# A change to a kernel

A Trainium2 kernel in raw Bass. Each change is traced through the code before it is run; then its result is given, and at the end why.

## The inputs

From the reference program:

~~~python
D_MODEL = 1024
BATCH = 1
SEQ = 256
DEPTH = 1
HEAD_DIM = 64
N_FOX_HEADS = 8
N_DSA_HEADS = 8
N_IDX_HEADS = 4
IDX_DIM = 64
TOPK_MAX = 256
Q_BLOCK = 128
N_BUCKETS = 32
MAX_DISTANCE = 128
D_FF = 4 * D_MODEL
EPS = 1e-6
FOX_W = N_FOX_HEADS * HEAD_DIM
DSA_W = N_DSA_HEADS * HEAD_DIM
SPLIT_SIZES = [
    FOX_W, FOX_W, FOX_W,
    N_FOX_HEADS,
    DSA_W, DSA_W, DSA_W,
    N_IDX_HEADS * IDX_DIM,
    IDX_DIM,
    N_IDX_HEADS,
    D_MODEL, D_MODEL,
]
D_IN = int(sum(SPLIT_SIZES))
SPLIT_POINTS = [int(v) for v in np.cumsum(SPLIT_SIZES)[:-1]]
DEPTH_2 = 2
N_MIXERS = 3
D_FF_2 = 2816
LN_EPS = 1e-5
DEEPNORM_ALPHA = (2 * DEPTH_2) ** 0.25
DEEPNORM_BETA = (8 * DEPTH_2) ** -0.25
A_HEADS = 8
A_HEAD_DIM = D_MODEL // A_HEADS
MOBA_BLOCK = 256
MOBA_TOPK = 3
MOBA_Q_CHUNK = 32
REL_BUCKETS = 32
REL_MAX_EXACT = REL_BUCKETS // 2
REL_MAX_DIST = 128
POOL_WINDOWS = (2, 4, 8, 16)
POOL_GROUP = D_MODEL // len(POOL_WINDOWS)
C_HEADS = 4
C_HEAD_DIM = D_MODEL // C_HEADS
def setup_inputs(seed=0):
    out = dict(first_inputs(seed))
    for name, value in second_inputs(seed + 1).items():
        if name != "x":
            out[name + "_2"] = value
    return out
def setup_inputs(seed=0):
    import zlib
    import numpy as np
    out = dict(_drawn_inputs(seed))
    spreads = {}
    factors = {'g_norm1': 4.212,
     'b_forget': 6.509,
     'g_norm2': 4.159,
     'g_final': 8.031,
     'rel_bias_2': 5.203}
    for name, (base, spread) in spreads.items():
        noise = np.random.default_rng([zlib.crc32(name.encode()), seed]).standard_normal(out[name].shape)
        drawn = base * np.exp(spread * noise) if base else spread * noise
        out[name] = __import__('jax').numpy.asarray(drawn.astype(out[name].dtype))
    for name, factor in factors.items():
        out[name] = (out[name] * factor).astype(out[name].dtype)
    return out
~~~

## The kernel

This version passes the check below. Parts that the changes do not touch are left out, as marked.

~~~python
from contextlib import ExitStack
import numpy as np
import concourse.bass as bass
from concourse import mybir
P = 128
TOK = 2
D = 1024
KT = D // P
HALF = 512
F32 = mybir.dt.float32
F32R = mybir.dt.float32r
ALU = mybir.AluOpType
ACT = mybir.ActivationFunctionType
AX = mybir.AxisListType
FOX = 512
DSA = 512
NF = 8
DH = 64
NI = 4
TOPK = 64
D_IN = 3 * FOX + NF + 3 * DSA + NI * DH + DH + NI + 2 * D
OFF_F = 3 * FOX
OFF_D = OFF_F + NF
OFF_I = OFF_D + 3 * DSA
N_I = NI * DH + DH + NI
OFF_G = OFF_I + N_I
MISC = N_I + NF
DFF = 4 * D
DFF2 = 2816
GC = 256
NB = 32
MH = 8
ALPHA = 4 ** 0.25
EPS = 1e-6
LN_EPS = 1e-5
MASKED = -1e30
TAKEN = -3e38
WINDOWS = (2, 4, 8, 16)
MODULATION = (2, 0, 1, 0, 3, 3, 3, 3, 3, 3, 3)
PIECES = sum(MODULATION)
CONSTANTS = 8
REV = 384
TABW = 256
def weight_units():
    units = []
    def add(name, kind, width, kts):
        units.append((name, kind, width, kts))
# ... lines 48 to 56 left out
    for part in range(2):
# ... lines 58 to 61 left out
    def ffn(f):
        for c in range(8):
            add(("gu", f, c), "wide", HALF, KT)
        for g in range(4):
            add(("dn", f, g), "deep", D, 4)
        for c in range(8, 11):
            add(("gu", f, c), "wide", HALF, KT)
        add(("dn", f, 4), "deep", D, 2)
        add(("dn", f, 5), "deep", D, 4)
# ... lines 71 to 84 left out
UNITS = weight_units()
UNIT = {u[0]: i for i, u in enumerate(UNITS)}
def psum_turns():
    keys = [("tab", 0)]
    def chain(n):
        keys.extend((n, t, h) for t in range(TOK) for h in range(2))
# ... lines 91 to 101 left out
    def ffn(f):
        keys.extend(("gu", f, c, t) for c in range(11) for t in range(TOK))
        chain(("f", f))
# ... lines 105 to 116 left out
TURN = psum_turns()
PLAIN = {"tab", "ada", "qi", "qd", "F", "kd", "qf", "kf", "moba"}
BY_SCALAR = {"qi", "qd", "kd", "qf", "kf", "moba"}
def counts(chosen):
    n, out = 0, {}
    for k in TURN:
        if chosen(k):
            n += 1
            out[k] = n
    return out
SPLIT_NO = counts(lambda k: k[0] not in PLAIN)
TMP_S = counts(lambda k: k[0] in BY_SCALAR)
TMP_V = counts(lambda k: k[0] not in BY_SCALAR and k[0] not in ("tab", "ada", "F", "pool", "y", "my"))
TG_NO = counts(lambda k: k[0] in ("up", "gu"))
TG_READ = {}
# ... lines 132 to 135 left out
def key_kt(key):
    return 4 * (key[1] % 4) if key[0] == "up" else 2 * (key[2] % 8)
ITEMS = [("d", h) for h in range(NF)] + [("f", h) for h in range(NF)] + [("m", h) for h in range(MH)]
DEEP = {n: i for i, n in enumerate(["br0", "br1", "wout", "mlp", "f0", "aout", "f1", "f2", "bout", "f3"])}
CHAIN = {n: i for i, n in enumerate(["h", "c1", "c2", ("f", 0), "c3", ("f", 1), ("f", 2), "c4", ("f", 3)])}
def build(nc, t, out):
    with ExitStack() as ctx:
        def sb(name, shape, dt=F32):
            return ctx.enter_context(nc.sbuf_tensor(name, shape, dt))
        def bank(name):
            return ctx.enter_context(nc.psum_tensor(name, [P, HALF], F32))
        def sem(name):
            return ctx.enter_context(nc.semaphore(name))
        RAW = sb("RAW", [P, 2, 2048])
        WH = sb("WH", [P, 2, 4096], F32R)
        WL = sb("WL", [P, 2, 4096], F32R)
        AH = sb("AH", [P, KT, 256], F32R)
        AL = sb("AL", [P, KT, 256], F32R)
        hid_at = (nc.sbuf_base + 31) // 32 * 32
        HH = sb("HH", [P, 16, 256], F32R)
        HL = sb("HL", [P, 16, 256], F32R)
        X = sb("X", [P, TOK, D])
        Z = sb("Z", [P, TOK, D])
        ROWS = sb("ROWS", [P, 2, D])
        TAB = sb("TAB", [P, 8, TABW])
        ADA = sb("ADA", [P, 4, D])
        PIECE = sb("PIECE", [P, 2, D])
        TMP = sb("TMP", [P, 2, HALF])
        TG = sb("TG", [P, TOK, HALF])
        PR = sb("PR", [P, 2, REV])
        PT = sb("PT", [P, 2, REV])
        SELM = sb("SELM", [P, REV], F32R)
        CMR = sb("CMR", [P, TABW], F32R)
        IDR = sb("IDR", [P, P], F32R)
        IDENT = sb("IDENT", [P, P])
        TRI = sb("TRI", [P, P])
        ONES = sb("ONES", [P, P])
        CM = sb("CM", [P, TABW])
        FT = sb("FT", [NF, 256])
        FTN = sb("FTN", [NF, 256])
        REL = sb("REL", [64, 8])
        CC = sb("CC", [P, KT])
        BF = sb("BF", [P, NF])
        WI = sb("WI", [P, TOK, NI])
        LF = sb("LF", [P, TOK, 3, NF])
        LFS = sb("LFS", [P, TOK, NF])
        M8 = sb("M8", [P, 8])
        ST = sb("ST", [P, TOK, 12])
        MV = sb("MV", [P, TOK, 2])
        VAR = sb("VAR", [P, TOK])
        RS = sb("RS", [P, TOK])
        NHALF = sb("NHALF", [P, 1])
        NM = sb("NM", [P, 2, 2])
        SM = sb("SM", [P, 2, 2])
        RC = sb("RC", [P, 2, 2])
        ONEHOT = sb("ONEHOT", [NB + 1, REV])
        def over(name, shape, at):
            return nc.alloc_sbuf_tensor_at(name, shape, F32, offset=hid_at + at)
        WADA = over("WADA", [P, 4, 2 * D], 0)
        QD, KD, QF, KF = (over(n, [P, 4, 256], 4096 * i) for i, n in enumerate(("QD", "KD", "QF", "KF")))
        SIG = over("SIG", [P, TOK, 2 * D], 16384)
        QM = over("QM", [P, MH, 256], 0)
        KM = over("KM", [P, MH, 256], 8192)
        VM = over("VM", [P, TOK, D], 16384)
        YM = over("YM", [P, TOK, D], 24576)
        UU = over("UU", [P, TOK, D], 8192)
        POOLM = over("POOLM", [P, 4, TOK, 256], 24576)
        QI = PT[:, :, :].rearrange("p a b -> p (a b)")[:, 0:512].rearrange("p (a b) -> p a b", a=2)
        KI = PT[:, 1, 128:384]
        REVROW = PR[0:8, 1, :]
        VD = Z[:, :, 0:512]
        VF = Z[:, :, 512:1024]
        YA = ROWS
        REVD = nc.dram_tensor("rev_rows", [2, P, 8, REV], F32, kind="Internal").ap()
        UP = [bank(f"UP{i}") for i in range(TOK)]
        Y = [[bank(f"Y{i}{h}") for h in range(2)] for i in range(TOK)]
        TB = [bank(f"TB{i}") for i in range(2)]
        SB = Y[0]
        PTB = Y[1][0]
        OB = Y[1][1]
        IDX = [Y[0][0], Y[0][1], Y[1][0], Y[1][1]]
# ... lines 217 to 243 left out
        lf_done = sem("lf_done")
        sig_done = sem("sig_done")
        var_done = sem("var_done")
        rs_done = sem("rs_done")
        v_seq = sem("v_seq")
        s_seq = sem("s_seq")
        g_seq = sem("g_seq")
# ... lines 251 to 260 left out
        in_rows = sem("in_rows")
# ... lines 262 to 268 left out
        def taps(u, tile_end):
            _, _, width, kts = UNITS[u]
            quarter = width * kts // 4
            return 4 * u + (tile_end + quarter - 1) // quarter
# ... lines 273 to 290 left out
        def emptied(b):
            return tr_free[b % 2], b // 2 + 1
        def item_views(a):
            kind, h = ITEMS[a]
            if kind == "m":
                return (QM[:, h, :], KM[:, h, :], VM[:, :, h * P:(h + 1) * P], YM[:, :, h * P:(h + 1) * P], P)
            q, k, v = (QD, KD, VD) if kind == "d" else (QF, KF, VF)
            o = 0 if kind == "d" else 512
            rows = slice(64 * (h % 2), 64 * (h % 2) + 64)
            return (q[rows, h // 2, :], k[rows, h // 2, :], v[:, :, h * DH:(h + 1) * DH],
                    YA[:, :, o + h * DH:o + (h + 1) * DH], DH)
        @block.sync
        def _(sp):
            gu, dn = t["ffn_w_gu_2"], t["ffn_w_down_2"]
            def src(name):
                k = name[0]
                i, j = (name[1] // 2, name[1] % 2) if k in ("gu", "dn") else (0, 0)
# ... lines 308 to 375 left out
        def _(gp):
            seq = [0]
            def step(ins):
                seq[0] += 1
                ins.then_inc(g_seq, 1)
                gp.wait_ge(g_seq, seq[0])
# ... lines 382 to 397 left out
            def table(n):
                gp.wait_ge(*emptied(TURN[("tab", n)]))
                gp.dma_start(REVD[n].rearrange("c h x -> h c x"),
                             REVROW[:, :].unsqueeze(1).to_broadcast([8, P, REV])).then_inc(rev_out, 16)
                gp.wait_ge(rev_out, 16 * (n + 1))
                start = REVD[n, 0, 0, P - 1:P]
                gp.dma_start(TAB[:, :, :], bass.AP(start.tensor, start.offset, [[8 * REV - 1, P], [REV, 8], [1, TABW]])
                             ).then_inc(in_tab, 16)
            def rsqrt(n, eps):
                for tok in range(TOK):
                    gp.wait_ge(var_done, 2 * n + tok + 1)
                    step(gp.tensor_scalar(VAR[:, tok:tok + 1], VAR[:, tok:tok + 1], eps, 1.0, ALU.add, ALU.mult))
                    gp.tensor_tensor(RS[:, tok:tok + 1], VAR[:, tok:tok + 1], NHALF[:, :], ALU.pow
                                     ).then_inc(rs_done, 1)
                    gp.wait_ge(rs_done, 2 * n + tok + 1)
            rsqrt(0, EPS)
            table(0)
            gp.wait_ge(tmp_v, TMP_V[("h", 1, 1)])
            step(gp.memset(ADA[:, :, :], 0.0))
            gp.dma_start(ADA[0:1, :, :], t["b_ada"][2 * D:6 * D].rearrange("(o a n) -> o a n", o=1, a=4)
                         ).then_inc(in_bias, 16)
            wada = t["w_ada"].rearrange("(p k) n -> p k n", k=KT)
            def pieces(first, end):
                for i in range(first, end):
                    if i >= 2:
                        gp.wait_ge(piece_used, i - 1)
                    gp.dma_start(PIECE[:, i % 2, :], wada[:, i % KT, 2 * D + (i // KT) * D:3 * D + (i // KT) * D]
                                 ).then_inc(in_piece[i % 2], 16)
# ... lines 426 to 432 left out
            def rows(before, layer, j):
                gp.wait_ge(tmp_v, TMP_V[(before, 1, 1)])
                gp.dma_start(ROWS[:, 0, :], t["ln_g_2"][layer, j].partition_broadcast(P)).then_inc(in_rows, 16)
                gp.dma_start(ROWS[:, 1, :], t["ln_b_2"][layer, j].partition_broadcast(P)).then_inc(in_rows, 16)
# ... lines 437 to 447 left out
            rsqrt(6, LN_EPS / ALPHA ** 2)
            gp.wait_ge(mm_done, 2 * UNIT[("dn", 2, 5)] + 2)
            gp.dma_start(POOLM[:, :, :, :], t["pool_m"]).then_inc(in_pool, 16)
            rows(("f", 2), 1, 1)
# ... lines 452 to 455 left out
        def _(pe):
            def three(dst, ah, al, wh, wl, first, last):
                pe.matmul(dst, ah, wh, start=first, stop=False)
                pe.matmul(dst, ah, wl, start=False, stop=False)
                return pe.matmul(dst, al, wh, start=False, stop=last)
            def quarters(u, tok, end):
                if tok == 0:
                    pe.wait_ge(wl_done, taps(u, end))
            def wide(u, tok, chain=None):
                _, _, width, kts = UNITS[u]
                if u in wide_before:
# ... lines 467 to 475 left out
                mm.then_inc(mm_done, 1)
            def deep(u, tok, ah, al, k0, first, last, product):
                kts = UNITS[u][3]
                ts = slice(tok * P, (tok + 1) * P)
# ... lines 480 to 489 left out
            def bank_of(key):
                b = TURN[key]
                if b >= 2:
                    pe.wait_ge(*emptied(b - 2))
                return TB[b % 2]
            def turn(key, blocks, source):
                dst = bank_of(key)
                if key in TMP_S:
                    pe.wait_ge(tmp_s, TMP_S[key])
                elif key in TMP_V:
                    pe.wait_ge(tmp_v, TMP_V[key])
                for i in range(blocks):
                    mm = pe.transpose(dst[:, i * P:(i + 1) * P], source[:, i * P:(i + 1) * P], IDENT[:, :])
                mm.then_inc(tr_done, 1)
            def from_tmp(key, blocks):
                turn(key, blocks, TMP[:, TURN[key] % 2, :])
            def chain_turns(name, tok, buf):
                for h in range(2):
                    turn((name, tok, h), 4, buf[:, tok, h * HALF:(h + 1) * HALF])
            def ready(key):
                pe.wait_ge(*emptied(TURN[key]))
# ... lines 511 to 531 left out
            def turn_probs(a):
                pe.wait_ge(p_done, a + 1)
                if a:
                    pe.wait_ge(pt_cp, a)
                for i in range(3):
                    mm = pe.transpose(PTB[:, i * P:(i + 1) * P], PR[:, a % 2, i * P:(i + 1) * P], IDENT[:, :])
                mm.then_inc(pt_tr, 1)
            def values(a):
                _, _, v, _, dh = item_views(a)
                pe.wait_ge(pt_cp, a + 1)
                if a:
                    pe.wait_ge(y_done, a)
                pt = PT[:, a % 2, :]
                pe.matmul(OB[:, 0:dh], pt[:, 0:P], v[:, 0, :], start=True, stop=True)
                pe.matmul(OB[:, P:P + dh], pt[:, P:2 * P], v[:, 0, :], start=True, stop=False)
                pe.matmul(OB[:, P:P + dh], pt[:, 2 * P:3 * P], v[:, 1, :], start=False, stop=True
                          ).then_inc(pv_done, 1)
            def slot(a, first, end):
                if first < a <= end:
                    turn_probs(a - 1)
                if a < end:
                    score(a)
                if first < a <= end:
                    values(a - 1)
# ... lines 556 to 558 left out
            def rev_row(n):
                dst = bank_of(("tab", n))
                pe.matmul(dst[0:8, 0:REV], REL[0:NB + 1, :], ONEHOT[:, :], start=True, stop=True
                          ).then_inc(tr_done, 1)
            def ada_sum(c, col):
                dst = bank_of(("ada", c))
                pe.matmul(dst[:, :], ONES[:, :], ADA[:, col // 2, (col % 2) * HALF:(col % 2 + 1) * HALF],
                          start=True, stop=True).then_inc(tr_done, 1)
# ... lines 567 to 573 left out
            for row, h in parts:
                pe.matmul(Y[row][h][:, :], ONES[:, :], ADA[:, row, h * HALF:(h + 1) * HALF],
                          start=False, stop=True).then_inc(ada_done, 1)
            chain_turns("h", 0, Z)
            att = 0
# ... lines 579 to 636 left out
            chain_turns("c1", 0, Z)
            def up_phase(names, blocks, chain, buf, late):
                for i, (unit, key) in enumerate(names):
                    u = UNIT[unit]
                    wide(u, 0, chain)
                    if chain:
                        chain_turns(chain, 1, buf)
                    for k in late:
                        from_tmp(k, blocks)
                    wide(u, 1, chain)
                    chain = None
                    from_tmp(key + (0,), blocks)
                    late = [key + (1,)]
                return late
            def down_phase(names, blocks, late, product, first, last, need):
                for i, (unit, k0) in enumerate(names):
                    u = UNIT[unit]
                    for tok in range(TOK):
                        ready(need[i] + (tok,))
                        deep(u, tok, HH, HL, k0, first and i == 0, last and i == len(names) - 1, product)
                        if tok == 0:
                            for k in late:
                                from_tmp(k, blocks)
                            late = []
# ... lines 661 to 670 left out
            def ffn(f, chain):
                late = up_phase([(("gu", f, c), ("gu", f, c)) for c in range(8)], 2, chain, X, [])
                down_phase([(("dn", f, g), 4 * g) for g in range(4)], 2, late, f"f{f}", True, False,
                           [("gu", f, 2 * g + 1) for g in range(4)])
                late = up_phase([(("gu", f, c), ("gu", f, c)) for c in range(8, 11)], 2, None, X, [])
                down_phase([(("dn", f, 4), 0), (("dn", f, 5), 2)], 2, late, f"f{f}", False, True,
                           [("gu", f, 8), ("gu", f, 10)])
# ... lines 678 to 759 left out
        def _(act):
            seq = [0]
            def step(ins):
                seq[0] += 1
                ins.then_inc(s_seq, 1)
                act.wait_ge(s_seq, seq[0])
            def round_unit(u, quarters=range(4)):
                if u >= len(UNITS):
                    return
                _, _, width, kts = UNITS[u]
                n = width * kts // 4
                if u >= 2:
                    act.wait_ge(mm_done, 2 * (u - 2) + 2)
                for q in quarters:
                    if q % 2 == 0:
                        act.wait_ge(raw_in[q // 2], 32 * (u + 1))
                    act.copy(WH[:, u % 2, q * n:(q + 1) * n], RAW[:, q // 2, (q % 2) * n:(q % 2 + 1) * n]
                             ).then_inc(wh_done, 1)
            def high(key, dst, n):
                act.wait_ge(tr_done, TURN[key] + 1)
                act.copy(dst, TB[TURN[key] % 2][:, 0:n].rearrange("p (k n) -> p k n", n=dst.shape[2])
                         ).then_inc(th_done, 1)
            def chain_high(name, tok):
                for h in range(2):
                    high((name, tok, h), AH[:, 4 * h:4 * h + 4, tok * P:(tok + 1) * P], HALF)
            def to_tmp(key, u, tok, n):
                act.wait_ge(mm_done, 2 * u + tok + 1)
                b = TURN[key]
                act.wait_ge(tr_done, b - 1)
                act.copy(TMP[:, b % 2, 0:n], UP[tok][:, 0:n])
            def taken(key, dst, n):
                act.wait_ge(tr_done, TURN[key] + 1)
                act.copy(dst, TB[TURN[key] % 2][:, 0:n].rearrange("p (k n) -> p k n", n=P)
                         ).then_inc(tr_free[TURN[key] % 2], 1)
            def index_in(tok):
                key = ("qi", tok)
                ts = slice(tok * P, (tok + 1) * P)
                act.wait_ge(tr_done, TURN[key] + 1)
                act.copy(QI[:, :, ts], TB[TURN[key] % 2][:, 0:2 * P].rearrange("p (a n) -> p a n", a=2))
                act.copy(KI[:, ts], TB[TURN[key] % 2][:, 2 * P:3 * P]).then_inc(tr_free[TURN[key] % 2], 1)
            def probs(a):
                act.wait_ge(m_done, a + 1)
                z = SB[a % 2] if ITEMS[a][0] == "f" else PR[:, a % 2, :]
                if a >= 2:
                    act.wait_ge(pt_tr, a - 1)
                for tok, lo, hi in ((0, 0, P), (1, P, REV)):
                    ins = act.activation(PR[:, a % 2, lo:hi], z[:, lo:hi], ACT.Exp,
                                         bias=NM[:, a % 2, tok:tok + 1], accum_out=SM[:, a % 2, tok:tok + 1])
                ins.then_inc(p_done, 1)
            def probs_copy(a):
                act.wait_ge(pt_tr, a + 1)
                if a >= 2:
                    act.wait_ge(pv_done, a - 1)
                act.copy(PT[:, a % 2, :], PTB[:, 0:REV]).then_inc(pt_cp, 1)
            def outputs(a):
                _, _, _, y, dh = item_views(a)
                act.wait_ge(rc_done, a + 1)
                act.wait_ge(pv_done, a + 1)
                act.activation(y[:, 0, :], OB[:, 0:dh], ACT.Copy, scale=RC[:, a % 2, 0:1])
                act.activation(y[:, 1, :], OB[:, P:P + dh], ACT.Copy, scale=RC[:, a % 2, 1:2]
                               ).then_inc(y_done, 1)
            def slot(a, first, end):
                if first < a <= end:
                    probs_copy(a - 1)
                if a < end:
                    probs(a)
                if first < a <= end:
                    outputs(a - 1)
# ... lines 828 to 832 left out
            for u in range(11):
                name = UNITS[u][0]
                for tok in range(TOK):
# ... lines 836 to 848 left out
                    if u == 0:
# ... lines 850 to 856 left out
                        step(act.activation(LF[:, tok, 1, :], LF[:, tok, 1, :], ACT.Exp, scale=-1.0))
                        act.activation(LF[:, tok, 2, :], LF[:, tok, 1, :], ACT.Ln, bias=1.0).then_inc(lf_mid, 1)
                    elif name[0] in places:
                        act.wait_ge(mm_done, 2 * u + tok + 1)
                        b = TURN[(name[0], tok)]
                        act.wait_ge(tr_done, b - 1)
                        act.activation(TMP[:, b % 2, :], UP[tok][:, :], ACT.Copy,
                                       scale=DH ** -0.5 if name[0] == "qf" else 1.0).then_inc(tmp_s, 1)
                    elif name[0] in ("vd", "vf"):
                        act.wait_ge(mm_done, 2 * u + tok + 1)
# ... lines 867 to 888 left out
            for tok in range(TOK):
                chain_high("y", tok)
            round_unit(UNIT[("br", 0)] + 1)
            round_unit(UNIT[("br", 1)] + 1)
            chain_high("m", 0)
            chain_high("m", 1)
            round_unit(UNIT[("wout", 0)] + 1)
            round_unit(UNIT[("wout", 1)] + 1)
            chain_high("c1", 0)
            def up_phase(names, nblk, func, chain, late):
                for i, (unit, key) in enumerate(names):
                    u = UNIT[unit]
                    if i == 0 and chain:
                        chain_high(chain, 1)
                    round_unit(u + 1)
                    for tok in range(TOK):
                        act.wait_ge(mm_done, 2 * u + tok + 1)
                        n = P * nblk
                        if TG_READ[key + (tok,)]:
                            act.wait_ge(tmp_v, TG_READ[key + (tok,)])
                        act.activation(TG[:, tok, 0:n], UP[tok][:, 0:n], func).then_inc(tg_done, 1)
                        if tok == 0:
                            for k, dst in late:
                                high(k, dst, n)
                            late = []
                        else:
                            k0 = key_kt(key)
                            high(key + (0,), HH[:, k0:k0 + nblk, 0:P], n)
                            late = [(key + (1,), HH[:, k0:k0 + nblk, P:256])]
                return late
            def down_phase(units, late, n):
                for i, unit in enumerate(units):
                    round_unit(UNIT[unit] + 1)
                    if i == 0:
                        for k, dst in late:
                            high(k, dst, n)
            for part in range(2):
                g4 = range(4 * part, 4 * part + 4)
                late = up_phase([(("up", g), ("up", g)) for g in g4], 4, ACT.Relu, "c1" if part == 0 else None, [])
                down_phase([("down", g) for g in g4], late, HALF)
            chain_high("c2", 0)
            def ffn(f, chain):
                late = up_phase([(("gu", f, c), ("gu", f, c)) for c in range(8)], 2, ACT.Silu, chain, [])
                down_phase([("dn", f, g) for g in range(4)], late, GC)
                late = up_phase([(("gu", f, c), ("gu", f, c)) for c in range(8, 11)], 2, ACT.Silu, None, [])
                down_phase([("dn", f, 4), ("dn", f, 5)], late, GC)
            ffn(0, "c2")
            chain_high(("f", 0), 0)
            att = 2 * NF
            late = None
            for i, c in enumerate((0, 2, 4, 1, 3, 5)):
                u = UNIT[("moba", c)]
                if i == 0:
                    chain_high(("f", 0), 1)
                round_unit(u + 1)
                for tok in range(TOK):
                    act.wait_ge(mm_done, 2 * u + tok + 1)
# ... lines 946 to 955 left out
                    elif tok == 1 and c < 4:
                        dst = (QM if c < 2 else KM)[:, 4 * (c % 2):4 * (c % 2) + 4, :]
                        taken(("moba", c, 0), dst[:, :, 0:P], HALF)
                        late = (("moba", c, 1), dst[:, :, P:256], HALF)
                    if i >= 3 and (tok == 0 or att < 2 * NF + 4):
                        slot(att, 2 * NF, 2 * NF + MH)
                        att += 1
# ... lines 963 to 965 left out
            for tok in range(TOK):
                chain_high("my", tok)
            round_unit(UNIT[("aout", 0)] + 1)
            round_unit(UNIT[("aout", 1)] + 1)
            chain_high("c3", 0)
            ffn(1, "c3")
            chain_high(("f", 1), 0)
            ffn(2, ("f", 1))
            chain_high(("f", 2), 0)
            chain_high(("f", 2), 1)
            round_unit(UNIT[("bin", 0)] + 1)
            round_unit(UNIT[("bin", 1)] + 1)
            for tok in range(TOK):
                act.wait_ge(mm_done, 2 * UNIT[("bin", 1)] + tok + 1)
                act.copy(UU[:, tok, 0:HALF], Y[tok][0][:, :])
                act.copy(UU[:, tok, HALF:D], Y[tok][1][:, :]).then_inc(uu_done, 1)
            for j in range(4):
                high(("pool", j), HH[:, 2 * j:2 * j + 2, :], HALF)
            round_unit(UNIT[("grp",)] + 1)
            chain_high("g", 0)
            chain_high("g", 1)
            round_unit(UNIT[("bout", 0)] + 1)
            round_unit(UNIT[("bout", 1)] + 1)
            chain_high("c4", 0)
            ffn(3, "c4")
        @block.vector
        def _(ve):
            seq = [0]
            def step(ins):
                seq[0] += 1
                ins.then_inc(v_seq, 1)
                ve.wait_ge(v_seq, seq[0])
            def split_unit(u, quarters=range(4)):
                if u >= len(UNITS):
                    return
                _, _, width, kts = UNITS[u]
                n = width * kts // 4
                for q in quarters:
                    ve.wait_ge(wh_done, 4 * u + q + 1)
                    o = slice(q * n, (q + 1) * n)
                    ve.tensor_tensor(WL[:, u % 2, o], RAW[:, q // 2, (q % 2) * n:(q % 2 + 1) * n],
                                     WH[:, u % 2, o].bitcast(F32), ALU.subtract).then_inc(wl_done, 1)
            def low(key, dst, hi, n):
                ve.wait_ge(th_done, SPLIT_NO[key])
                ve.tensor_tensor(dst, TB[TURN[key] % 2][:, 0:n].rearrange("p (k n) -> p k n", n=dst.shape[2]),
                                 hi.bitcast(F32), ALU.subtract).then_inc(tr_free[TURN[key] % 2], 1)
            def chain_low(name, tok, halves=(0, 1)):
                for h in halves:
                    s = (slice(None), slice(4 * h, 4 * h + 4), slice(tok * P, (tok + 1) * P))
                    low((name, tok, h), AL[s], AH[s], HALF)
            def first_low(name, u):
                chain_low(name, 0, (0,))
                split_unit(u, (1,))
                chain_low(name, 0, (1,))
                split_unit(u, (2, 3))
            def plain(key, dst, rows, n):
                ve.wait_ge(tr_done, TURN[key] + 1)
                ve.tensor_copy(dst, TB[TURN[key] % 2][0:rows, 0:n]).then_inc(tr_free[TURN[key] % 2], 1)
            def logits(a):
# ... lines 1025 to 1027 left out
                if kind != "f":
# ... lines 1029 to 1034 left out
                    step(ve.scalar_tensor_tensor(z[:, P:REV], SB[a % 2][:, P:REV], scale, TAB[:, h, :],
                                                 ALU.mult, ALU.add))
                elif a >= 2:
                    ve.wait_ge(p_done, a - 1)
                ve.tensor_reduce(NM[:, a % 2, 0:1], z[:, 0:P], AX.X, ALU.max, negate=True)
                ve.tensor_reduce(NM[:, a % 2, 1:2], z[:, P:REV], AX.X, ALU.max, negate=True).then_inc(m_done, 1)
            def slot(a, first, end):
                if a < end:
                    logits(a)
                if first < a <= end:
                    ve.wait_ge(p_done, a)
                    ve.reciprocal(RC[:, (a - 1) % 2, :], SM[:, (a - 1) % 2, :]).then_inc(rc_done, 1)
            def stats(buf, tok, rms):
                for h in range(2):
                    ins = ve.bn_stats(ST[:, tok, 6 * h:6 * h + 6], buf[:, tok, h * HALF:(h + 1) * HALF])
                step(ins)
                ins = ve.bn_aggr(MV[:, tok, :], ST[:, tok, :])
                step(ins)
                if rms:
                    ins = ve.scalar_tensor_tensor(VAR[:, tok:tok + 1], MV[:, tok, 0:1], MV[:, tok, 0:1],
                                                  MV[:, tok, 1:2], ALU.mult, ALU.add)
                else:
                    ins = ve.tensor_copy(VAR[:, tok:tok + 1], MV[:, tok, 1:2])
                ins.then_inc(var_done, 1)
            def normalise(name, tok, src, dst, rms, gain, offset, turned=True):
                for h in range(2):
                    s = slice(h * HALF, (h + 1) * HALF)
                    if rms:
                        ins = ve.tensor_tensor(Z[:, tok, s], src[:, tok, s], gain[:, s], ALU.mult)
                    else:
                        ins = ve.scalar_tensor_tensor(Z[:, tok, s], src[:, tok, s], MV[:, tok, 0:1], gain[:, s],
                                                      ALU.subtract, ALU.mult)
                step(ins)
                ve.wait_ge(rs_done, 2 * CHAIN[name] + tok + 1)
                for h in range(2):
                    s = slice(h * HALF, (h + 1) * HALF)
                    if offset is None:
                        ins = ve.tensor_scalar(dst[:, tok, s], Z[:, tok, s], RS[:, tok:tok + 1], None, ALU.mult)
                    else:
                        ins = ve.scalar_tensor_tensor(dst[:, tok, s], Z[:, tok, s], RS[:, tok:tok + 1],
                                                      offset[:, s], ALU.mult, ALU.add)
                    ins.then_inc(tmp_v if turned else out_ready, 1)
            ve.wait_ge(g_seq, CONSTANTS)
# ... lines 1078 to 1081 left out
            for k in range(KT):
                ve.wait_ge(in_wada[k % 4], 16 * (k // 4 + 1))
                if k == 0:
                    ins = ve.tensor_scalar(acc, WADA[:, 0, :], CC[:, 0:1], None, ALU.mult)
                else:
                    ins = ve.scalar_tensor_tensor(acc, WADA[:, k % 4, :], CC[:, k:k + 1], acc, ALU.mult, ALU.add)
                ins.then_inc(wada_used, 1)
                ve.wait_ge(wada_used, k + 1)
                if k == 3:
                    ve.wait_ge(in_x, 16)
                    for tok in range(TOK):
                        stats(X, tok, True)
                if k == 5:
                    for tok in range(TOK):
                        ve.wait_ge(rs_done, tok + 1)
                        ins = ve.tensor_scalar(Z[:, tok, :], X[:, tok, :], RS[:, tok:tok + 1], None, ALU.mult)
                    step(ins)
                    plain(("tab", 0), REVROW[:, :], 8, REV)
            ve.wait_ge(in_rows, 16)
            def modulated(tok, h):
                s = slice(h * HALF, (h + 1) * HALF)
                if tok == 0:
                    ve.wait_ge(ada_done, 2 * h + 2)
                    step(ve.scalar_tensor_tensor(ADA[:, 1, s], Y[1][h][:, :], 1.0, ROWS[:, 0, s], ALU.add, ALU.mult))
                step(ve.tensor_tensor(Z[:, tok, s], Z[:, tok, s], ADA[:, 1, s], ALU.mult))
                ve.tensor_tensor(Z[:, tok, s], Z[:, tok, s], Y[0][h][:, :], ALU.add).then_inc(tmp_v, 1)
# ... lines 1108 to 1115 left out
            def modulation(n):
                for _ in range(n):
# ... lines 1118 to 1124 left out
                    ve.scalar_tensor_tensor(dst, PIECE[:, i % 2, :], CC[:, i % KT:i % KT + 1], dst,
                                            ALU.mult, ALU.add).then_inc(piece_used, 1)
                    ve.wait_ge(piece_used, i + 1)
                    piece[0] += 1
            def forget_in(tok):
                ve.wait_ge(tmp_s, tok + 1)
                ve.tensor_scalar(WI[:, tok, :], UP[tok][:, 320:324], NI ** -0.5, None, ALU.mult)
                ve.tensor_tensor(LF[:, tok, 0, :], UP[tok][:, 324:332], BF[:, :], ALU.add).then_inc(lf_in, 1)
            def forget_out(tok):
                ve.wait_ge(lf_mid, tok + 1)
                ve.scalar_tensor_tensor(LFS[:, tok, :], LF[:, tok, 0, :], 0.0, LF[:, tok, 2, :],
                                        ALU.min, ALU.subtract).then_inc(lf_done, 1)
# ... lines 1137 to 1151 left out
            def top_keys(lo, hi):
                for _ in range(TOPK // 8):
                    step(ve.max(M8[:, :], PR[:, 1, lo:hi]))
                    step(ve.match_replace(PR[:, 1, lo:hi], M8[:, :], PR[:, 1, lo:hi], TAKEN))
                ve.tensor_scalar(SELM[:, lo:hi], PR[:, 1, lo:hi], TAKEN / 3, MASKED, ALU.is_gt, ALU.mult
                                 ).then_inc(sel_done, 1)
# ... lines 1158 to 1212 left out
            for c in (8, 9):
                ve.wait_ge(*emptied(TURN[("ada", c)]))
            step(ve.scalar_tensor_tensor(ADA[:, 2, :], ADA[:, 2, :], 1.0, ROWS[:, 0, :], ALU.add, ALU.mult))
            def gated(u, tok, gate):
                ve.wait_ge(mm_done, 2 * u + tok + 1)
                for h in range(2):
                    s = slice(h * HALF, (h + 1) * HALF)
                    ins = ve.tensor_tensor(Z[:, tok, s], Y[tok][h][:, :], gate[:, s], ALU.mult)
                ins.then_inc(y_free[tok], 1)
                ve.wait_ge(y_free[tok], DEEP["wout" if gate is ADA_G1 else "mlp"] + 1)
                step(ve.tensor_tensor(X[:, tok, :], X[:, tok, :], Z[:, tok, :], ALU.add))
            ADA_G1 = ADA[:, 0, :]
            ADA_G2 = ADA[:, 3, :]
            split_unit(UNIT[("wout", 1)] + 1, (0,))
            for tok in range(TOK):
                gated(UNIT[("wout", 1)], tok, ADA_G1)
                stats(X, tok, True)
                normalise("c1", tok, X, Z, True, ADA[:, 2, :], ADA[:, 1, :])
                if tok == 0:
                    first_low("c1", UNIT[("wout", 1)] + 1)
            def up_phase(names, nblk, square, chain, late):
                for i, (unit, key) in enumerate(names):
                    u = UNIT[unit]
                    if i == 0 and chain:
                        chain_low(chain, 1)
                    split_unit(u + 1)
                    n = P * nblk
                    for tok in range(TOK):
                        b = TURN[key + (tok,)]
                        ve.wait_ge(tg_done, TG_NO[key + (tok,)])
                        ve.wait_ge(tr_done, b - 1)
                        other = TG[:, tok, 0:n] if square else UP[tok][:, n:2 * n]
                        ve.tensor_tensor(TMP[:, b % 2, 0:n], TG[:, tok, 0:n], other, ALU.mult).then_inc(tmp_v, 1)
                        if tok == 0:
                            for k, s in late:
                                low(k, HL[s], HH[s], n)
                            late = []
                        else:
                            k0 = key_kt(key)
                            low(key + (0,), HL[:, k0:k0 + nblk, 0:P], HH[:, k0:k0 + nblk, 0:P], n)
                            late = [(key + (1,), (slice(None), slice(k0, k0 + nblk), slice(P, 256)))]
                return late
            def down_phase(units, late, n, pieces=0, last=False):
                for i, unit in enumerate(units):
                    at_end = last and i == len(units) - 1
                    split_unit(UNIT[unit] + 1, (0,) if at_end else range(4))
                    if i == 0:
                        for k, s in late:
                            low(k, HL[s], HH[s], n)
                    modulation(pieces)
            for part in range(2):
                g4 = range(4 * part, 4 * part + 4)
                late = up_phase([(("up", g), ("up", g)) for g in g4], 4, True, "c1" if part == 0 else None, [])
                down_phase([("down", g) for g in g4], late, HALF, 2 if part == 0 else 0, part == 1)
                if part == 0:
                    for c in (10, 11):
                        plain(("ada", c), ADA_G2[:, (c % 2) * HALF:(c % 2 + 1) * HALF], P, HALF)
            for tok in range(TOK):
                gated(UNIT[("down", 7)], tok, ADA_G2)
                stats(X, tok, True)
                normalise("c2", tok, X, X, True, ROWS[:, 1, :], None)
                if tok == 0:
                    first_low("c2", UNIT[("down", 7)] + 1)
            def layer_norm(name, unit, product, factor, rows, turned=True):
                u = UNIT[unit]
                for tok in range(TOK):
                    ve.wait_ge(mm_done, 2 * u + tok + 1)
                    for h in range(2):
                        s = slice(h * HALF, (h + 1) * HALF)
                        ins = ve.scalar_tensor_tensor(Z[:, tok, s], Y[tok][h][:, :], factor, X[:, tok, s],
                                                      ALU.mult, ALU.add)
                    ins.then_inc(y_free[tok], 1)
                    ve.wait_ge(y_free[tok], DEEP[product] + 1)
                    stats(Z, tok, False)
                    ve.wait_ge(in_rows, 48 + 32 * (rows + 1))
                    normalise(name, tok, Z, X, False, ROWS[:, 0, :], ROWS[:, 1, :], turned)
                    if tok == 0 and turned:
                        first_low(name, u + 1)
            def ffn(f, chain):
                late = up_phase([(("gu", f, c), ("gu", f, c)) for c in range(8)], 2, False, chain, [])
                down_phase([("dn", f, g) for g in range(4)], late, GC)
                late = up_phase([(("gu", f, c), ("gu", f, c)) for c in range(8, 11)], 2, False, None, [])
                down_phase([("dn", f, 4), ("dn", f, 5)], late, GC, last=True)
            ffn(0, "c2")
            layer_norm(("f", 0), ("dn", 0, 5), "f0", 0.5 / ALPHA, 0)
            att = 2 * NF
# ... lines 1299 to 1342 left out
_INS = ["x", "c", "w_ada", "b_ada", "g_norm1", "w_in", "b_forget", "rel_bias", "w_branch_fox", "w_branch_dsa",
        "w_out", "g_norm2", "w_mlp1", "w_mlp2", "g_final", "rel_bias_2", "ln_g_2", "ln_b_2", "ffn_w_gu_2",
        "ffn_w_down_2", "a_w_in_2", "a_w_out_2", "b_w_in_2", "b_w_group_2", "b_scale_2", "b_w_out_2"]
def reversed_buckets():
    x = np.arange(REV)
    dist = 2 * P - 1 - x
    n = np.maximum(dist, 0)
    exact = NB // 2
    big = exact + (np.log(np.maximum(n, 1).astype(np.float32) / np.float32(exact))
                   / np.float32(np.log(128 / exact)) * np.float32(NB - exact)).astype(np.int32)
    bucket = np.where(n < exact, n, np.minimum(big, NB - 1))
    hot = np.zeros((NB + 1, REV), np.float32)
    hot[np.where(dist >= 0, bucket, NB), x] = 1.0
    return hot
def pooling():
    m = np.zeros((P, len(WINDOWS), TOK, TOK * P), np.float32)
    for g, w in enumerate(WINDOWS):
        for tt in range(TOK * P):
            for s in range(max(0, tt - w + 1), tt + 1):
                m[s % P, g, s // P, tt] += np.float32(1.0 / min(tt + 1, w))
            m[tt % P, g, tt // P, tt] -= 1.0
    return m
def kernel(**inputs):
# ... lines 1366 to 1372 left out
    for name, a in given.items():
        a = np.ascontiguousarray(a)
        arrays[f"in_{name}"] = a
        tensors[name] = nc.dram_tensor(f"in_{name}", a.shape, mybir.dt.from_np(a.dtype), kind="ExternalInput").ap()
    out = nc.dram_tensor("out_0", (1, TOK * P, D), F32, kind="ExternalOutput").ap()
# ... lines 1378 to 1381 left out
~~~

## The check

Each version is built for the chip and then run in the instruction-level simulator with its race detector on. The run must end, and the outputs must be finite and agree with the reference within bounds. A version can fail by a data race, a semaphore race, a deadlock, NaN or inf, wrong values, a read of memory that it has not written, or a refusal by the build. The simulator fills memory that was never written with NaN and refuses most reads of bytes that still belong to an earlier tile.

## Change 1, to the kernel above

~~~diff
--- before.py
+++ after.py
@@ -184,6 +184,9 @@
         MV = sb("MV", [P, TOK, 2])
         VAR = sb("VAR", [P, TOK])
         RS = sb("RS", [P, TOK])
+        SUMS = sb("SUMS", [P, TOK, 2])
+        SQ = sb("SQ", [P, TOK, 2])
+        MEAN = sb("MEAN", [P, TOK, 2])
         NHALF = sb("NHALF", [P, 1])
         NM = sb("NM", [P, 2, 2])
         SM = sb("SM", [P, 2, 2])
@@ -244,6 +247,8 @@
         lf_done = sem("lf_done")
         sig_done = sem("sig_done")
         var_done = sem("var_done")
+        sums_done = sem("sums_done")
+        sq_done = sem("sq_done")
         rs_done = sem("rs_done")
         v_seq = sem("v_seq")
         s_seq = sem("s_seq")
@@ -405,8 +410,13 @@
                              ).then_inc(in_tab, 16)
             def rsqrt(n, eps):
                 for tok in range(TOK):
-                    gp.wait_ge(var_done, 2 * n + tok + 1)
-                    step(gp.tensor_scalar(VAR[:, tok:tok + 1], VAR[:, tok:tok + 1], eps, 1.0, ALU.add, ALU.mult))
+                    if n == 0:
+                        gp.wait_ge(var_done, tok + 1)
+                        a, b = VAR[:, tok:tok + 1], 0.0
+                    else:
+                        gp.wait_ge(sq_done, 2 * (n - 1) + tok + 1)
+                        a, b = SQ[:, tok, 0:1], SQ[:, tok, 1:2]
+                    step(gp.tensor_scalar(VAR[:, tok:tok + 1], a, b, eps, ALU.add, ALU.add))
                     gp.tensor_tensor(RS[:, tok:tok + 1], VAR[:, tok:tok + 1], NHALF[:, :], ALU.pow
                                      ).then_inc(rs_done, 1)
                     gp.wait_ge(rs_done, 2 * n + tok + 1)
@@ -782,6 +792,18 @@
             def chain_high(name, tok):
                 for h in range(2):
                     high((name, tok, h), AH[:, 4 * h:4 * h + 4, tok * P:(tok + 1) * P], HALF)
+            def squares(name, tok, rms):
+                src, bias = (X, 0.0) if rms else (Z, MEAN[:, tok, 1:2])
+                act.wait_ge(sums_done, 2 * CHAIN[name] + tok - 1)
+                for h in range(2):
+                    ins = act.activation(TG[:, h, :], src[:, tok, h * HALF:(h + 1) * HALF], ACT.Square,
+                                         bias=bias, scale=D ** -0.5, accum_out=SQ[:, tok, h:h + 1])
+                ins.then_inc(sq_done, 1)
+            def norm_high(name, u, rms):
+                squares(name, 0, rms)
+                round_unit(u, (2, 3))
+                chain_high(name, 0)
+                squares(name, 1, rms)
             def to_tmp(key, u, tok, n):
                 act.wait_ge(mm_done, 2 * u + tok + 1)
                 b = TURN[key]
@@ -893,8 +915,8 @@
             chain_high("m", 0)
             chain_high("m", 1)
             round_unit(UNIT[("wout", 0)] + 1)
-            round_unit(UNIT[("wout", 1)] + 1)
-            chain_high("c1", 0)
+            round_unit(UNIT[("wout", 1)] + 1, (0, 1))
+            norm_high("c1", UNIT[("wout", 1)] + 1, True)
             def up_phase(names, nblk, func, chain, late):
                 for i, (unit, key) in enumerate(names):
                     u = UNIT[unit]
@@ -916,24 +938,25 @@
                             high(key + (0,), HH[:, k0:k0 + nblk, 0:P], n)
                             late = [(key + (1,), HH[:, k0:k0 + nblk, P:256])]
                 return late
-            def down_phase(units, late, n):
+            def down_phase(units, late, n, last=False):
                 for i, unit in enumerate(units):
-                    round_unit(UNIT[unit] + 1)
+                    at_end = last and i == len(units) - 1
+                    round_unit(UNIT[unit] + 1, (0, 1) if at_end else range(4))
                     if i == 0:
                         for k, dst in late:
                             high(k, dst, n)
             for part in range(2):
                 g4 = range(4 * part, 4 * part + 4)
                 late = up_phase([(("up", g), ("up", g)) for g in g4], 4, ACT.Relu, "c1" if part == 0 else None, [])
-                down_phase([("down", g) for g in g4], late, HALF)
-            chain_high("c2", 0)
+                down_phase([("down", g) for g in g4], late, HALF, part == 1)
+            norm_high("c2", UNIT[("down", 7)] + 1, True)
             def ffn(f, chain):
                 late = up_phase([(("gu", f, c), ("gu", f, c)) for c in range(8)], 2, ACT.Silu, chain, [])
                 down_phase([("dn", f, g) for g in range(4)], late, GC)
                 late = up_phase([(("gu", f, c), ("gu", f, c)) for c in range(8, 11)], 2, ACT.Silu, None, [])
-                down_phase([("dn", f, 4), ("dn", f, 5)], late, GC)
+                down_phase([("dn", f, 4), ("dn", f, 5)], late, GC, True)
             ffn(0, "c2")
-            chain_high(("f", 0), 0)
+            norm_high(("f", 0), UNIT[("dn", 0, 5)] + 1, False)
             att = 2 * NF
             late = None
             for i, c in enumerate((0, 2, 4, 1, 3, 5)):
@@ -966,12 +989,12 @@
             for tok in range(TOK):
                 chain_high("my", tok)
             round_unit(UNIT[("aout", 0)] + 1)
-            round_unit(UNIT[("aout", 1)] + 1)
-            chain_high("c3", 0)
+            round_unit(UNIT[("aout", 1)] + 1, (0, 1))
+            norm_high("c3", UNIT[("aout", 1)] + 1, False)
             ffn(1, "c3")
-            chain_high(("f", 1), 0)
+            norm_high(("f", 1), UNIT[("dn", 1, 5)] + 1, False)
             ffn(2, ("f", 1))
-            chain_high(("f", 2), 0)
+            norm_high(("f", 2), UNIT[("dn", 2, 5)] + 1, False)
             chain_high(("f", 2), 1)
             round_unit(UNIT[("bin", 0)] + 1)
             round_unit(UNIT[("bin", 1)] + 1)
@@ -985,9 +1008,11 @@
             chain_high("g", 0)
             chain_high("g", 1)
             round_unit(UNIT[("bout", 0)] + 1)
-            round_unit(UNIT[("bout", 1)] + 1)
-            chain_high("c4", 0)
+            round_unit(UNIT[("bout", 1)] + 1, (0, 1))
+            norm_high("c4", UNIT[("bout", 1)] + 1, False)
             ffn(3, "c4")
+            for tok in range(TOK):
+                squares(("f", 3), tok, False)
         @block.vector
         def _(ve):
             seq = [0]
@@ -1044,34 +1069,30 @@
                 if first < a <= end:
                     ve.wait_ge(p_done, a)
                     ve.reciprocal(RC[:, (a - 1) % 2, :], SM[:, (a - 1) % 2, :]).then_inc(rc_done, 1)
-            def stats(buf, tok, rms):
+            def stats(tok):
                 for h in range(2):
-                    ins = ve.bn_stats(ST[:, tok, 6 * h:6 * h + 6], buf[:, tok, h * HALF:(h + 1) * HALF])
+                    ins = ve.bn_stats(ST[:, tok, 6 * h:6 * h + 6], X[:, tok, h * HALF:(h + 1) * HALF])
                 step(ins)
-                ins = ve.bn_aggr(MV[:, tok, :], ST[:, tok, :])
-                step(ins)
-                if rms:
-                    ins = ve.scalar_tensor_tensor(VAR[:, tok:tok + 1], MV[:, tok, 0:1], MV[:, tok, 0:1],
-                                                  MV[:, tok, 1:2], ALU.mult, ALU.add)
-                else:
-                    ins = ve.tensor_copy(VAR[:, tok:tok + 1], MV[:, tok, 1:2])
-                ins.then_inc(var_done, 1)
+                step(ve.bn_aggr(MV[:, tok, :], ST[:, tok, :]))
+                ve.scalar_tensor_tensor(VAR[:, tok:tok + 1], MV[:, tok, 0:1], MV[:, tok, 0:1],
+                                        MV[:, tok, 1:2], ALU.mult, ALU.add).then_inc(var_done, 1)
             def normalise(name, tok, src, dst, rms, gain, offset, turned=True):
+                mid = Z if rms else X
                 for h in range(2):
                     s = slice(h * HALF, (h + 1) * HALF)
                     if rms:
-                        ins = ve.tensor_tensor(Z[:, tok, s], src[:, tok, s], gain[:, s], ALU.mult)
+                        ins = ve.tensor_tensor(mid[:, tok, s], src[:, tok, s], gain[:, s], ALU.mult)
                     else:
-                        ins = ve.scalar_tensor_tensor(Z[:, tok, s], src[:, tok, s], MV[:, tok, 0:1], gain[:, s],
+                        ins = ve.scalar_tensor_tensor(mid[:, tok, s], src[:, tok, s], MEAN[:, tok, 0:1], gain[:, s],
                                                       ALU.subtract, ALU.mult)
                 step(ins)
                 ve.wait_ge(rs_done, 2 * CHAIN[name] + tok + 1)
                 for h in range(2):
                     s = slice(h * HALF, (h + 1) * HALF)
                     if offset is None:
-                        ins = ve.tensor_scalar(dst[:, tok, s], Z[:, tok, s], RS[:, tok:tok + 1], None, ALU.mult)
+                        ins = ve.tensor_scalar(dst[:, tok, s], mid[:, tok, s], RS[:, tok:tok + 1], None, ALU.mult)
                     else:
-                        ins = ve.scalar_tensor_tensor(dst[:, tok, s], Z[:, tok, s], RS[:, tok:tok + 1],
+                        ins = ve.scalar_tensor_tensor(dst[:, tok, s], mid[:, tok, s], RS[:, tok:tok + 1],
                                                       offset[:, s], ALU.mult, ALU.add)
                     ins.then_inc(tmp_v if turned else out_ready, 1)
             ve.wait_ge(g_seq, CONSTANTS)
@@ -1090,7 +1111,7 @@
                 if k == 3:
                     ve.wait_ge(in_x, 16)
                     for tok in range(TOK):
-                        stats(X, tok, True)
+                        stats(tok)
                 if k == 5:
                     for tok in range(TOK):
                         ve.wait_ge(rs_done, tok + 1)
@@ -1220,13 +1241,13 @@
                     ins = ve.tensor_tensor(Z[:, tok, s], Y[tok][h][:, :], gate[:, s], ALU.mult)
                 ins.then_inc(y_free[tok], 1)
                 ve.wait_ge(y_free[tok], DEEP["wout" if gate is ADA_G1 else "mlp"] + 1)
-                step(ve.tensor_tensor(X[:, tok, :], X[:, tok, :], Z[:, tok, :], ALU.add))
+                ve.tensor_tensor(X[:, tok, :], X[:, tok, :], Z[:, tok, :], ALU.add).then_inc(sums_done, 1)
+                ve.wait_ge(sums_done, 2 * CHAIN["c1" if gate is ADA_G1 else "c2"] + tok - 1)
             ADA_G1 = ADA[:, 0, :]
             ADA_G2 = ADA[:, 3, :]
             split_unit(UNIT[("wout", 1)] + 1, (0,))
             for tok in range(TOK):
                 gated(UNIT[("wout", 1)], tok, ADA_G1)
-                stats(X, tok, True)
                 normalise("c1", tok, X, Z, True, ADA[:, 2, :], ADA[:, 1, :])
                 if tok == 0:
                     first_low("c1", UNIT[("wout", 1)] + 1)
@@ -1269,7 +1290,6 @@
                         plain(("ada", c), ADA_G2[:, (c % 2) * HALF:(c % 2 + 1) * HALF], P, HALF)
             for tok in range(TOK):
                 gated(UNIT[("down", 7)], tok, ADA_G2)
-                stats(X, tok, True)
                 normalise("c2", tok, X, X, True, ROWS[:, 1, :], None)
                 if tok == 0:
                     first_low("c2", UNIT[("down", 7)] + 1)
@@ -1280,10 +1300,12 @@
                     for h in range(2):
                         s = slice(h * HALF, (h + 1) * HALF)
                         ins = ve.scalar_tensor_tensor(Z[:, tok, s], Y[tok][h][:, :], factor, X[:, tok, s],
-                                                      ALU.mult, ALU.add)
+                                                      ALU.mult, ALU.add, accum_out=SUMS[:, tok, h:h + 1])
                     ins.then_inc(y_free[tok], 1)
                     ve.wait_ge(y_free[tok], DEEP[product] + 1)
-                    stats(Z, tok, False)
+                    s0, s1 = SUMS[:, tok, 0:1], SUMS[:, tok, 1:2]
+                    ve.tensor_scalar(MEAN[:, tok, 1:2], s0, s1, -D ** -1.5, ALU.add, ALU.mult).then_inc(sums_done, 1)
+                    step(ve.tensor_scalar(MEAN[:, tok, 0:1], s0, s1, 1 / D, ALU.add, ALU.mult))
                     ve.wait_ge(in_rows, 48 + 32 * (rows + 1))
                     normalise(name, tok, Z, X, False, ROWS[:, 0, :], ROWS[:, 1, :], turned)
                     if tok == 0 and turned:
~~~

### Trace

1. The hunks in order.
 - Allocations: SUMS, SQ and MEAN, each [P, 2, 2] fp32.
 - Semaphores: sums_done and sq_done.
 - GpSimd `rsqrt`: for n > 0 it waits on sq_done and writes VAR from SQ.
 - ScalarE: new `squares` (reads X or Z, writes TG and SQ) and `norm_high`. The last weight unit is rounded as quarters (0, 1), then (2, 3). `down_phase` gains `last`. `squares` also runs for ("f", 3).
 - VectorE: `stats` is kept for chain "h" only. `normalise` uses `mid` (X for layer norm). `gated` increments sums_done. `layer_norm` takes SUMS through accum_out and writes MEAN.

2. Space. In bytes per partition:
 - RAW, WH and WL make 81920.
 - AH, AL, HH and HL bring 131072.
 - X, Z, ROWS and TAB bring 163840.
 - ADA and PIECE bring 188416. TMP and TG bring 196608. PR and PT bring 202752.
 - SELM, CMR, four [P, P] squares, CM, FT, FTN and ONEHOT bring 211968.
 - REL, CC, BF, WI, LF, LFS, M8 and ST add 512; MV, VAR, RS, NHALF, NM, SM and RC add at most 224 at 32 bytes each. The total is 212704.
 - The three new tensors add 48, or 96 if padded: 212800.
 The Trainium skill's SBUF page leaves about 208 KiB. It fits by less than 200 bytes, and whatever lies below the first tensor is not printed. A small doubt about the build remains.

3. Semaphore values. `act.wait_ge(sums_done, 2 * CHAIN[name] + tok - 1)`: c1 (index 1) gives 1 and 2, c2 gives 3 and 4, ("f", 0) gives 5 and 6, ("f", 3) (index 8) gives 15 and 16. VectorE increments once per token, in CHAIN order, from `gated` (4) and `layer_norm` (12), 16 in all. GpSimd waits `2 * (n - 1) + tok + 1`: n = 1 gives 1 and 2; n = 6 gives 11 and 12; n = 8 gives 15 and 16. ScalarE increments sq_done once per `squares`, on c1, c2, f0, c3, f1, f2, c4 and f3: 16. Only one engine increments each semaphore, so the counts agree.

4. Does chain "h" still have its variance? `stats(tok)` writes VAR and increments var_done to 1 and 2; `rsqrt(0, EPS)` waits for `tok + 1`, then computes VAR + 0.0 + eps. The old var_done waits for n ≥ 1 went together with their increments.

5. Arithmetic. For rms, Square(x/32) summed over two halves is sum(x²)/1024. For layer norm, MEAN[1] = (s0 + s1) · -(1024 ** -1.5), that is -mean/32, since `-D ** -1.5` negates the power. Square(z/32 - mean/32) then sums to the variance. MEAN[0] = (s0 + s1)/1024. GpSimd adds both halves and eps, which is still `LN_EPS / ALPHA ** 2` for layer norm. The values match the old formulas.

6. Operand legality. SQ, SUMS and MEAN slices are [P, 1] fp32 in SBUF. The GpSimd operands SQ and VAR are SBUF. The VectorE sum has one PSUM input, Y, with X in SBUF. An ACTIVATE takes a per-partition bias and an accumulator output, as the Trainium skill's ScalarE page states. The Trainium skill does not say how this builder initialises accum_out on `scalar_tensor_tensor`; a plain row sum with op1 = add is its evident meaning.

7. Can SUMS or MEAN be read too early? The second `scalar_tensor_tensor` increments y_free and VectorE waits on it before reading SUMS; the first half is earlier on a strict FIFO queue. MEAN[:, tok, 1] carries sums_done itself, and ScalarE waits for that. MEAN[:, tok, 0] goes through `step` before `normalise` reads it. In `gated` the X sum carries sums_done, which both ScalarE and VectorE wait on. SQ half 0 precedes half 1 on the ACT FIFO, and half 1 carries sq_done.

8. Does VectorE overwrite what `squares` reads? For c1 and c2, ScalarE reads X while `normalise` writes `mid` = Z. c2's dst is X, but that write follows `ve.wait_ge(rs_done, ...)`, and rs_done follows sq_done on GpSimd. For layer norm ScalarE reads Z while VectorE writes `mid` = X, and X's residual read was finished by the y_free wait. Earlier PE transposes of X fed matmuls that precede this mm_done. Z is rewritten only after the same rs_done. Every overlap is between different buffers or behind rs_done.

9. TG as a scratch output: both `TG[:, h, :]` halves are written for each token.
 - Earlier readers are VectorE products, which precede sums_done on VectorE's queue.
 - `squares(name, 1)` after `squares(name, 0)`: sums_done for token 1 follows VectorE's token 0 rs_done wait, hence sq_done for token 0.
 - The next `up_phase` writes TG: ScalarE first runs `chain_high(chain, 1)`, whose tr_done needs tmp_v for token 1, which needs rs_done and sq_done for token 1.
 No later instruction reads the scratch values before they are replaced by the activation that tg_done announces.

10. Reuse of the small tensors. SQ is rewritten after the next sums_done, which VectorE issues after waiting rs_done, and that follows GpSimd's read under `step`. RS is rewritten after the next sq_done, which follows VectorE's multiplies by RS. MEAN[:, tok, 1] was read by ScalarE before sq_done, and VectorE has since waited rs_done.

11. Could the engines wait in a circle? At c1, with u the unit after ("wout", 1):
 - ScalarE rounds quarters 0 and 1, so VectorE's `split_unit(..., (0,))` can finish. Unit ("wout", 1) was already fully rounded, so its matmuls finish and sums_done reaches 1.
 - `squares` 0 releases GpSimd; rs_done releases VectorE; tmp_v releases PE.
 - ScalarE meanwhile rounds quarters 2 and 3, needing wh-side conditions only: mm_done of unit u - 2 and the raw loads.
 - `chain_high` gives th_done; `first_low` takes half 0, quarter 1, half 1 and quarters 2 and 3, all available.
 - VectorE reaches token 1, sums_done 2; `squares` 1 runs and the loop closes.
 In the middle, ("f", 0) goes the same way after `down_phase(..., True)`, and `first_low` there uses `u + 1`. At the end, ("dn", 3, 5) is the last unit: `round_unit` returns at once, and two `squares` follow `ffn(3, "c4")`. VectorE's `layer_norm` is `turned=False` there and waits rs_done. For ("f", 2), `chain_high` for token 1 comes after `squares` 1.

12. Left-out lines: the VectorE code around aout and bout is hidden; `first_low` splits quarters 1 to 3 itself, so only quarter 0 can be expected beforehand. Other uses of TG in the hidden lines cannot be judged.

13. Weighing. No fault was found. The riskiest new access is the ScalarE read of X in c2 beside VectorE's in-place write of X, closed by `ve.wait_ge(rs_done, 2 * CHAIN[name] + tok + 1)`. Remaining doubts are the small space margin and the accum_out form. The forecast is a pass.

Verdict before the run: it passes the check (chance of passing: 85 in 100).

### Result

The version passed the check.

## Why change 1 passed

A near version failed with a data race:

~~~text
RaceCondition: Single-core race (core 0)
WRITE(Z) without proper synchronization with prior op READ(Z) which is Activation instruction #427, but this WRITE is only synchronized with Activation instructions through #425.
Prior Instruction I-9548 : ACT Activation wait:S[sums_done]>=5 out=[dt.float32@TG_set:[[1024, 128], [1, 512]], dt.float32@SQ_set:[[4, 128], [1, 1]]] in=[dt.float32@Z_set:[[2048, 128], [1, 512]], dt.float32@MEAN_set+1:[[4, 128], [1, 1]], 0.03125, 0] func=ActivationFunctionType.Square 
[cut]
~~~

From that version to this one:

~~~diff
--- before.py
+++ after.py
@@ -1078,10 +1078,11 @@
                                         MV[:, tok, 1:2], ALU.mult, ALU.add).then_inc(var_done, 1)
             def normalise(name, tok, src, dst, rms, gain, offset, turned=True):
+                mid = Z if rms else X
                 for h in range(2):
                     s = slice(h * HALF, (h + 1) * HALF)
                     if rms:
-                        ins = ve.tensor_tensor(Z[:, tok, s], src[:, tok, s], gain[:, s], ALU.mult)
+                        ins = ve.tensor_tensor(mid[:, tok, s], src[:, tok, s], gain[:, s], ALU.mult)
                     else:
-                        ins = ve.scalar_tensor_tensor(Z[:, tok, s], src[:, tok, s], MEAN[:, tok, 0:1], gain[:, s],
+                        ins = ve.scalar_tensor_tensor(mid[:, tok, s], src[:, tok, s], MEAN[:, tok, 0:1], gain[:, s],
                                                       ALU.subtract, ALU.mult)
                 step(ins)
@@ -1090,7 +1091,7 @@
                     s = slice(h * HALF, (h + 1) * HALF)
                     if offset is None:
-                        ins = ve.tensor_scalar(dst[:, tok, s], Z[:, tok, s], RS[:, tok:tok + 1], None, ALU.mult)
+                        ins = ve.tensor_scalar(dst[:, tok, s], mid[:, tok, s], RS[:, tok:tok + 1], None, ALU.mult)
                     else:
-                        ins = ve.scalar_tensor_tensor(dst[:, tok, s], Z[:, tok, s], RS[:, tok:tok + 1],
+                        ins = ve.scalar_tensor_tensor(dst[:, tok, s], mid[:, tok, s], RS[:, tok:tok + 1],
                                                       offset[:, s], ALU.mult, ALU.add)
                     ins.then_inc(tmp_v if turned else out_ready, 1)
~~~

The easiest place to break is `layer_norm`. It increments `sums_done`, and from then on ScalarE's `squares` reads Z while VectorE, with no wait on `sq_done`, runs the first pass of `normalise`. `mid = Z if rms else X` keeps that pass away from the bytes under read: for layer norm it writes X, whose residual read ended before the `y_free` wait. For rms the roles swap: ScalarE reads X and the pass writes Z. The second pass comes after `ve.wait_ge(rs_done, 2 * CHAIN[name] + tok + 1)`, and `rs_done` follows `sq_done` through GpSimd.

The near version wrote Z in both branches. Its message names the Square activation waiting `sums_done` >= 5, which is ("f", 0), token 0, first half: the TG, SQ and Z offsets are 0, and MEAN is at +1. A write of Z was ordered only through Activation #425, while the read is #427. The writer is cut from the message, but the only write of Z that the diff takes away is the `scalar_tensor_tensor` into `Z[:, tok, s]` with `MEAN[:, tok, 0:1]`, and without it the race is gone. The rule, from the message and the code: a write needs an ordering wait after another engine's read of the same bytes. The engines run in parallel and order only through semaphores, as the Trainium skill's architecture page states.

On a chip. No chip run of this version is shown, and a pass in the simulator leaves that open.

The trace in hindsight. The forecast was right. Step 8 decided it: ScalarE "reads Z while VectorE writes `mid` = X", with the later rewrite of Z behind `rs_done`. In the near version that same pass wrote Z, and it raced with this read. Step 13 ranked the X read in c2 as riskiest; that one is closed by the `rs_done` line it quotes.

Recounted: 212800 bytes against about 208 KiB, `sums_done` 1 to 16, `sq_done` waits 11 and 12 for n = 6, and -mean/32 all hold.

The pass settles two open doubts, the space in step 2 and accum_out on `scalar_tensor_tensor` in step 6, which rested on its "evident meaning". Step 12 left other uses of TG and the VectorE code around aout and bout open; the run found no fault there.

To carry over. When a statistic moves to another engine, list what the first engine still writes between signalling that engine and waiting for its result; each such write must go to bytes the other engine is not reading, or follow an ordering wait.
